# A change to a kernel

A Trainium2 kernel in raw Bass. Each change is traced through the code before it is run; then its result is given, and at the end why.

## The inputs

From the reference program:

~~~python
D_MODEL = 2048
BATCH = 1
SEQ = 128
DEPTH = 1
DEC_BATCH = 1
DEC_SEQ = 128
PAST_LEN = 128
GRID_W = 64
H_A = 8
DK_A = 128
DV_A = 128
CONV_K = 3
CHUNK = 64
H_B = 8
DQK_B = 64
DV_B = 2 * DQK_B
Q_BLOCK = 128
ROPE_BASE = 10000.0
N_GROUPS = 4
E_PER_GROUP = 8
N_EXPERTS = N_GROUPS * E_PER_GROUP
TOP_K = 2
D_FF_E = D_MODEL // 4
EPS = 1e-6
QKV_A = 2 * H_A * DK_A + H_A * DV_A
IN_SIZES = (QKV_A, H_A * DV_A, 2 * H_A, 2 * H_A, H_B * 2 * DQK_B, H_B * 2 * DQK_B, H_B * DV_B, 2 * D_MODEL)
N_IN = QKV_A + H_A * DV_A + 4 * H_A + 2 * H_B * 2 * DQK_B + H_B * DV_B + 2 * D_MODEL
F32 = jnp.float32
kernel_name = 'hybrid_deltanet_diffattn_hmoe_dit_step'
~~~

The reference program's inputs, by name, type and shape:

~~~text
x_prompt: float32 [1, 128, 2048]
x_sample: float32 [1, 128, 2048]
c: float32 [1, 2048]
state_delta: float32 [1, 1, 2, 8, 128, 128]
cache_k: float32 [1, 1, 8, 128, 128]
cache_v: float32 [1, 1, 8, 128, 128]
c_ctx: float32 [2048]
w_ada: float32 [1, 2048, 12288]
b_ada: float32 [1, 12288]
norm_mix: float32 [1, 2048]
norm_ffn: float32 [1, 2048]
w_in: float32 [1, 2048, 11296]
conv_a: float32 [1, 3, 3072]
a_log: float32 [1, 2, 8]
dt_bias: float32 [1, 2, 8]
onorm_a: float32 [1, 128]
lam: float32 [1, 4, 64]
subln_b: float32 [1, 128]
w_up_a: float32 [1, 1024, 2048]
w_up_b: float32 [1, 1024, 2048]
w_o: float32 [1, 2048, 2048]
w_rg: float32 [1, 2048, 4]
b_rg: float32 [1, 4]
w_re: float32 [1, 2048, 32]
b_re: float32 [1, 32]
w_e_gate: float32 [1, 32, 2048, 512]
w_e_up: float32 [1, 32, 2048, 512]
w_e_down: float32 [1, 32, 512, 2048]
norm_final: float32 [2048]
~~~

## The kernel

This version passes the check below. Parts that the changes do not touch are left out, as marked.

~~~python
from contextlib import ExitStack
import numpy as np
import concourse.bass as bass
from concourse import mybir
F32 = mybir.dt.float32
I32 = mybir.dt.int32
ALU = mybir.AluOpType
ACT = mybir.ActivationFunctionType
AX = mybir.AxisListType.X
P = 128
NP = 2
D = 2048
KT = D // P
H = 8
HD = H * P
GW = 64
NG, EG = 4, 8
NE = NG * EG
FF = 512
EPS = 1e-6
LAM_INIT = 0.2
SLOTS = 8
SW = 2048
CAP = 64
PAIRS = NE // 2
MAX_SLABS = NP * P // CAP
LEVELS = 7
QKV_A = 3 * HD
R_IN = 4
R_BG = R_IN + 7
BG_ADA = [3, 3, 4, 4, 2, 2, 5, 5]
R_GM = R_BG + 16
R_UPA, R_UPB, R_O, R_MOE = R_GM + 8, R_GM + 10, R_GM + 12, R_GM + 16
HW = SW // 2
UNITS = 96
C_ID, C_ONE, C_U, C_SU, C_IOTA, C_SEL, C_COS, C_SIN, C_TIE, C_THR, C_SEL2 = (
    0, 128, 256, 512, 640, 704, 960, 1024, 1088, 1096, 1099)
C_N = 1104
A_CONV, A_GATE, A_QB, A_OBT, A_OAT, A_TMP, A_N = 0, 6144, 8192, 14336, 16384, 18432, 24324
# ... lines 40 to 53 left out
    for half, pos in enumerate((i // GW, i % GW)):
# ... lines 55 to 61 left out
    lv = np.zeros((P, LEVELS, 2, P), np.float32)
# ... lines 63 to 69 left out
def program(nc, x_prompt, x_sample, c, state_delta, cache_k, cache_v, c_ctx, w_ada, b_ada, norm_mix, norm_ffn,
# ... lines 71 to 74 left out
    with ctx:
        sb = lambda name, *shape, dt=F32: ctx.enter_context(nc.sbuf_tensor(name, [P, *shape], dt))
        sem = lambda name: ctx.enter_context(nc.semaphore(name))
        ring = sb("ring", SLOTS, SW)
        hT = sb("hT", KT, NP * P)
        gate_rows = sb("gate_rows", 2, D)
        cst = sb("cst", C_N)
        arena = sb("arena", A_N)
        silu_cT = sb("silu_cT", KT, 32)
        cT = sb("cT", NP, KT)
        vecT = sb("vecT", P)
        cw = sb("cw", 3, 24)
# ... lines 87 to 90 left out
        alog = sb("alog", 16)
# ... lines 92 to 97 left out
        ba = sb("ba", NP, 32)
        sc = sb("sc", 2, 48)
        beta = sb("beta", NP, 16)
# ... lines 101 to 104 left out
        lam_t = sb("lam_t", 8)
# ... lines 106 to 109 left out
        ps = ctx.enter_context(nc.psum_tensor("ps", [P, 8, 512], F32))
        ident = cst[:, C_ID:C_ID + P]
        ones = cst[:, C_ONE:C_ONE + P]
        U = [cst[:, C_U + d * P:C_U + (d + 1) * P] for d in range(2)]
# ... lines 114 to 116 left out
        def ar(at, n):
            return arena[:, at:at + n]
        def heads(ap):
            return ap.rearrange("p (h d) -> p h d", d=P)
        def per_head(ap, n=P):
            return ap.unsqueeze(2).to_broadcast([P, ap.shape[1], n])
        def over_heads(ap, m=H):
            return ap.unsqueeze(1).to_broadcast([P, m, ap.shape[1]])
        def banks(a, n):
            return ps[:, a:a + n, :].rearrange("p b n -> p (b n)")
# ... lines 127 to 130 left out
        convT = ar(A_CONV, 6144).rearrange("p (m t) -> p m t", t=NP * P)
        gateS = ar(A_GATE, 2048).rearrange("p (a n) -> p a n", a=NP)
        qkvb = ar(A_QB, 6144).rearrange("p (s a n) -> p s a n", s=3, a=NP)
        obT = ar(A_OBT, 2048).rearrange("p (h t) -> p h t", t=NP * P)
        oaT = ar(A_OAT, 2048).rearrange("p (h t) -> p h t", t=NP * P)
        slot_full = [sem(f"slot_full{j}") for j in range(SLOTS)]
        slot_used = [sem(f"slot_used{j}") for j in range(SLOTS)]
        round_done = slot_used[SLOTS - 1]
# ... lines 139 to 149 left out
        xn_ready = sem("xn_ready")
        xn_turned = sem("xn_turned")
        hT_saved = sem("hT_saved")
        ba_done = sem("ba_done")
        ba_saved = sem("ba_saved")
        conv_mid = sem("conv_mid")
        in_saved = sem("in_saved")
        conv_done = sem("conv_done")
        dve_step = sem("dve_step")
        act_step = sem("act_step")
        kv_out = sem("kv_out")
        bag_exp = sem("bag_exp")
        bag_dve = sem("bag_dve")
        bag_ready = sem("bag_ready")
# ... lines 164 to 195 left out
        dl_M = sem("dl_M")
        dl_X = sem("dl_X")
        dl_Xs = sem("dl_Xs")
        dl_Y = sem("dl_Y")
        dl_T = sem("dl_T")
        dl_S0 = sem("dl_S0")
        dl_S0r = sem("dl_S0r")
        dl_R = sem("dl_R")
# ... lines 204 to 264 left out
        E_, Aqk, At, X_, T_, Tt = (heads(ar(A_QB + n * 1024, 1024)) for n in range(6))
        M_, V_, O_, K_ = (heads(ar(A_TMP + n * 1024, 1024)) for n in range(4))
        lvl = ar(A_TMP + 4096, LEVELS * 256).rearrange("p (n d i) -> p n d i", n=LEVELS, d=2)
# ... lines 268 to 288 left out
        def router(*shape):
            n = int(np.prod(shape))
            rt_at[0] += n
            t = rt[:, rt_at[0] - n:rt_at[0]]
            return t.rearrange("p (a b) -> p a b", a=shape[0]) if len(shape) > 1 else t
# ... lines 294 to 309 left out
        IN_COLS = [0, 1024, 2048, 3072, 4128, 5152, 6176]
        GM_COL = 7200
# ... lines 312 to 314 left out
            def load(j, r, dst, src):
                if r > 0:
                    sp.wait_ge(slot_used[j], r)
                sp.dma_start(dst, src).then_inc(slot_full[j], 16)
# ... lines 319 to 374 left out
        def _(pe):
            def full(j, r):
                pe.wait_ge(slot_full[j], 16 * (r + 1))
            def turn_norm(n):
                src = (xin, xn2)[n]
                for b in range(8):
                    for kk in range(2):
                        for p in range(NP):
                            last = pe.transpose(ps[:, b, (2 * kk + p) * P:(2 * kk + p + 1) * P],
                                                src[:, p, (2 * b + kk) * P:(2 * b + kk + 1) * P], ident)
                    last.then_inc(xn_turned, 1)
# ... lines 386 to 388 left out
            def turn_mod(s):
                pe.wait_ge(ada_saved, s + 1)
                for k in range(KT):
                    last = pe.matmul(ps[:, 4 * s, 2 * k:2 * k + 2], ada_rows[:, s, k * P:(k + 1) * P], sel2,
                                     start=True, stop=True)
                last.then_inc(mod_turned, 1)
            pe.wait_ge(silu_ready, 2)
            for s in range(2):
                if s == 1:
                    pe.wait_ge(vec_saved, 3)
                for q in range(4):
                    for j in range(4):
                        full((4 * q + j) % SLOTS, 2 * s + q // 2)
                    for n in range(4):
                        for j in range(4):
# ... lines 404 to 407 left out
                            if n == 3:
                                mm.then_inc(slot_used[k % SLOTS], 1)
                if s == 1:
                    turn_mod(0)
# ... lines 412 to 415 left out
            turn_norm(0)
            pe.wait_ge(hT_saved, 8)
            pe.wait_ge(small_in, 16 * 10)
            for p in range(NP):
                for k in range(KT):
                    mm = pe.matmul(ps[:, 7, 32 * p:32 * p + 32], hT[:, k, p * P:(p + 1) * P], w_ba[:, k, :],
                                   start=(k == 0), stop=(k == KT - 1))
            mm.then_inc(ba_done, 1)
            def in_group(n, r, turned):
                b0 = 4 * (n % 2)
                for j in range(SLOTS):
                    full(j, r)
                    w = ring[:, j, :].rearrange("p (k n) -> p k n", k=2)
                    for kk in range(2):
                        k = 2 * j + kk
                        if turned:
                            for m in range(8):
                                mm = pe.matmul(ps[:, b0 + m // 2, 256 * (m % 2):256 * (m % 2) + 256],
                                               w[:, kk, m * P:(m + 1) * P], hT[:, k, :],
                                               start=(k == 0 and m % 2 == 0), stop=(k == KT - 1),
                                               skip_group_check=True)
                        else:
                            for p in range(NP):
                                for h in range(2):
                                    mm = pe.matmul(ps[:, b0 + 2 * p + h, :], hT[:, k, p * P:(p + 1) * P],
                                                   w[:, kk, h * 512:(h + 1) * 512], start=(k == 0), stop=(k == KT - 1))
                    mm.then_inc(slot_used[j], 1)
                return mm
            for n in range(7):
                if n == 1:
                    pe.wait_ge(ba_saved, 1)
                if n >= 2:
                    pe.wait_ge(in_saved, n - 1)
                in_group(n, R_IN + n, n < 3)
            unit = [0]
            def stream(n):
                for u in range(unit[0], min(unit[0] + n, UNITS)):
                    grp, part = (u // 4, u % 4) if u < 32 else (8 + (u - 32) // 8, (u - 32) % 8)
                    b0 = 4 + 2 * (grp % 2)
                    if part == 0:
                        if grp == 0:
                            pe.wait_ge(in_saved, 6)
                        elif grp == 1:
                            pe.wait_ge(in_saved, 7)
                        else:
                            pe.wait_ge(bg_saved, grp - 1)
                        if 2 <= grp < 6:
                            pe.wait_ge(bg_kept, grp - 1)
                    if grp < 8:
                        for j in range(4):
                            full((4 * part + j) % SLOTS, R_BG + 2 * grp + part // 2)
                        for n2 in range(2):
                            for j in range(4):
                                k = 4 * part + j
                                mm = pe.matmul(ps[32 * j:32 * j + 32, b0 + n2, :], silu_cT[:, k, :],
                                               ring[:, k % SLOTS, n2 * 512:(n2 + 1) * 512], start=(part == 0),
                                               stop=(part == 3), tile_position=(0, 32 * j))
                                if n2 == 1:
                                    mm.then_inc(slot_used[k % SLOTS], 1)
                        if part == 2 and 1 <= grp < 5:
                            pe.wait_ge(bg_saved, grp)
                            for k in range(8):
                                mm = pe.matmul(ps[:, 4 + 2 * ((grp - 1) % 2), 2 * k:2 * k + 2],
                                               row_q[:, grp - 1, k * P:(k + 1) * P], sel2, start=True, stop=True)
                            mm.then_inc(bg_turned, 1)
                    else:
                        full(part, R_GM + grp - 8)
                        w = ring[:, part, 0:HW].rearrange("p (k n) -> p k n", k=2)
                        for kk in range(2):
                            for p in range(NP):
                                k = 2 * part + kk
                                mm = pe.matmul(ps[:, b0 + p, :], hT[:, k, p * P:(p + 1) * P], w[:, kk, :],
                                               start=(k == 0), stop=(k == KT - 1))
                        mm.then_inc(slot_used[part], 1)
                unit[0] += n
# ... lines 491 to 567 left out
            def each_head(bank, lhs, rhs):
                for h in range(H):
                    mm = pe.matmul(ps[:, bank + h // 4, (h % 4) * P:(h % 4 + 1) * P], lhs(h), rhs(h),
                                   start=True, stop=True)
                return mm
            for p in range(NP):
# ... lines 574 to 585 left out
                for d in range(2):
# ... lines 587 to 590 left out
                    for b in range(2):
                        mm = pe.matmul(ps[:, b, :], ones, At[:, 4 * b:4 * b + 4, :], start=True, stop=True)
                    mm.then_inc(dl_gcb, 1)
                    for b in range(2):
                        pe.matmul(ps[:, 2 + b, :], ones, Aqk[:, 4 * b:4 * b + 4, :], start=True, stop=True)
                    pe.wait_ge(dl_diff, n + 1)
                    each_head(0, kTh, kTh).then_inc(dl_gram, 1)
                    stream(1)
                    pe.wait_ge(dl_A, 2 * n + 1)
                    each_head(0, kTh, qTh).then_inc(dl_gram, 1)
                    if p == 1:
                        pe.wait_ge(dl_A, 2 * n + 1)
                        pe.wait_ge(s0_in, 16 * (d + 1))
                        each_head(2, kTh, lambda h: K_[:, h, :]).then_inc(dl_S0, 1)
                        pe.wait_ge(dl_A, 2 * n + 2)
                        each_head(0, qTh, lambda h: K_[:, h, :]).then_inc(dl_S0, 1)
                        stream(1)
                        pe.wait_ge(dl_S0r, 2 * d + 2)
                    else:
                        pe.wait_ge(dl_A, 2 * n + 2)
                    for lv in range(LEVELS):
                        pe.wait_ge(dl_M, LEVELS * n + lv + 1)
                        each_head(0, lambda h: M_[:, h, :], lambda h: ident if lv == 0 else T_[:, h, :]).then_inc(dl_X, 1)
                        if lv:
                            pe.wait_ge(dl_Xs, (LEVELS - 1) * n + lv)
                            if lv < LEVELS - 1:
                                each_head(2, lambda h: Tt[:, h, :], lambda h: X_[:, h, :])
                            each_head(0, lambda h: X_[:, h, :], lambda h: Tt[:, h, :]).then_inc(dl_Y, 1)
                        stream(1)
                    pe.wait_ge(dl_T, n + 1)
                    pe.wait_ge(dl_R, n + 1)
                    each_head(2, lambda h: Tt[:, h, :], lambda h: E_[:, h, :]).then_inc(dl_V, 1)
                    stream(1)
                    pe.wait_ge(dl_Vs, n + 1)
                    each_head(0, lambda h: Aqk[:, h, :], lambda h: M_[:, h, :]).then_inc(dl_O, 1)
                    if p == 0:
                        stream(1)
                        pe.wait_ge(dl_Vd, d + 1)
                        each_head(2, lambda h: K_[:, h, :], lambda h: X_[:, h, :]).then_inc(dl_S, 1)
                stream(2)
                pe.wait_ge(dl_on, p + 1)
# ... lines 632 to 634 left out
            def spread_gate(n, first, bank, done):
                for p in range(NP):
                    if first + p > 0:
                        pe.wait_ge(gt_saved, first + p)
                    for b in range(4):
                        last = pe.matmul(ps[:, bank + b, :], sel_row[p], gate_rows[:, n, b * 512:(b + 1) * 512],
                                         start=True, stop=True)
                    last.then_inc(done, 1)
                    stream(2)
# ... lines 644 to 712 left out
            def gather(half, t):
                if half == 0:
                    pe.wait_ge(mo_P, t)
                for k in range(8 * half, 8 * half + 8):
                    for p in range(NP):
                        mm = pe.matmul(ps[:, 3 + k // 4, (k % 4) * P:(k % 4 + 1) * P], h2[:, p, k * P:(k + 1) * P],
                                       onehot[:, p, :], start=(p == 0), stop=(p == 1))
                mm.then_inc(mo_gath, 1)
            def scatter(v):
                pe.wait_ge(mo_dns, v)
                pe.wait_ge(mo_PTs, v)
                for j in range(8):
                    if j >= 4:
                        pe.wait_ge(mo_ys, v * 8 + (j - 3))
                    pe.matmul(ps[:, 3 + j % 4, :], ohT[:, j // 4, :], oe[:, (j % 4) * 512:(j % 4 + 1) * 512],
                              start=True, stop=True).then_inc(mo_y, 1)
            def expand(part, v):
                for q in range(4):
                    for e in range(2):
                        pe.wait_ge(slot_full[2 * q + e], (v * 3 + (R_MOE - 3 + part + 1)) * 16)
                    for kk in range(4):
                        for e in range(2):
                            k = 4 * q + kk
                            mm = pe.matmul(ps[CAP * e:CAP * e + CAP, part, :], hg[:, k, CAP * e:CAP * e + CAP],
                                           ring[:, 2 * q + e, kk * 512:(kk + 1) * 512],
                                           start=(k == 0), stop=(k == KT - 1))
                            if kk == 3:
                                mm.then_inc(slot_used[2 * q + e], 1)
# ... lines 741 to 778 left out
        def _(dve):
            count = [0]
            def step(ins):
                ins.then_inc(dve_step, 1)
                count[0] += 1
                dve.wait_ge(dve_step, count[0])
            tt, ts, stt, red = dve.tensor_tensor, dve.tensor_scalar, dve.scalar_tensor_tensor, dve.tensor_reduce
            MUL, ADD, SUB, MAX, EQ = ALU.mult, ALU.add, ALU.subtract, ALU.max, ALU.is_equal
            roots = [0]
            def rsqrt_mean(ssq, out, n):
                w = ssq.shape[1]
                ts(ms[:, 0:w], ssq, 1.0 / n, EPS, MUL, ADD).then_inc(ms_ready, 1)
                roots[0] += 1
                dve.wait_ge(root_ready, roots[0])
                step(dve.reciprocal(out, rs[:, 0:w]))
# ... lines 794 to 808 left out
            def scaled_gain(n):
                gain = vecT[:, 96 + 16 * n:112 + 16 * n].unsqueeze(2).to_broadcast([P, KT, NP])
                step(stt(modA[:, n, :, :], mod[:, 3 * n + 1, :, :], 1.0, gain, ADD, MUL))
            scaled_gain(0)
            def modulate(n):
                for b in range(8):
                    out = hT[:, 2 * b:2 * b + 2, :].rearrange("p k (a t) -> p (k a) t", a=NP)
                    a = modA[:, n, 2 * b:2 * b + 2, :].rearrange("p k a -> p (k a)")
                    s = mod[:, 3 * n, 2 * b:2 * b + 2, :].rearrange("p k a -> p (k a)")
                    dve.wait_ge(xn_turned, 8 * n + b + 1)
                    step(tt(out, heads(ps[:, b, :]), per_head(a), MUL))
                    tt(out, out, per_head(s), ADD).then_inc(hT_saved, 1)
            modulate(0)
            dve.wait_ge(ba_done, 1)
            dve.tensor_copy(ba[:, :, :], ps[:, 7, 0:64].rearrange("p (a n) -> p a n", a=NP)).then_inc(ba_saved, 1)
            dve.wait_ge(ba_saved, 1)
            dve.wait_ge(small_in, 16 * 10)
# ... lines 826 to 832 left out
            step(red(lam_t[:, 1:2], lamv[:, 2, :], AX, ADD))
            step(ts(subln[:, :], subln[:, :], 1.0 - LAM_INIT, None, MUL))
            stt(sp_, al, -1.0, al, MUL, MAX).then_inc(bag_dve, 1)
            def conv(n):
                dve.wait_ge(conv_mid, n + 1)
                for m in range(8):
                    src = ps[:, 4 * (n % 2) + m // 2, 256 * (m % 2):256 * (m % 2) + 256].rearrange("p (a t) -> p a t", a=NP)
                    dst = convT[:, 8 * n + m, :].rearrange("p (a t) -> p a t", a=NP)
                    step(stt(dst[:, :, 1:P], src[:, :, 0:P - 1], cw[:, 0, 8 * n + m:8 * n + m + 1], dst[:, :, 1:P], MUL, ADD))
                    last = stt(dst[:, :, 0:P - 1], src[:, :, 1:P], cw[:, 2, 8 * n + m:8 * n + m + 1], dst[:, :, 0:P - 1], MUL, ADD)
                last.then_inc(in_saved, 1)
            for n in range(3):
                conv(n)
            dve.wait_ge(bag_exp, 1)
            step(ts(sc[:, :, 0:32], sc[:, :, 0:32], 1.0, None, ADD))
            step(tt(lam_t[:, 2:3], lam_t[:, 0:1], lam_t[:, 1:2], SUB))
            step(ts(lam_t[:, 2:3], lam_t[:, 2:3], LAM_INIT, None, ADD))
            dve.reciprocal(beta[:, :, :], sg_).then_inc(bag_dve, 1)
            dve.wait_ge(bag_exp, 2)
            step(stt(al, al, 0.0, sp_, MAX, ADD))
            step(stt(g[:, :, :], al, -1.0, over_heads(alog[:, :], NP), MUL, MUL))
            dve.tensor_copy(sc[:, 0, 32:33], g[:, 0, 0:1]).then_inc(bag_ready, 1)
            for p in range(NP):
                nk = 1 + p
                dve.wait_ge(in_saved, 7)
                if p == 1:
                    dve.wait_ge(at_pT, 1)
# ... lines 860 to 873 left out
                K = nk * P
# ... lines 875 to 878 left out
                for r in range(nk):
# ... lines 880 to 884 left out
                    tt(c5[:, :, hn * r:hn * (r + 1), :], scores, mx3.unsqueeze(3).to_broadcast([P, 2, hn, K]),
                       SUB).then_inc(at_cent, 1)
                dve.wait_ge(at_exp, p + 1)
                step(red(den[:, :], c4, AX, ADD))
                step(dve.reciprocal(den[:, :], den[:, :]))
                step(ts(den[:, 8:16], den[:, 8:16], lam_t[:, 2:3], None, MUL))
                step(tt(c4, c4, per_head(den[:, :], K), MUL))
                tt(c4[:, 0:8, :], c4[:, 0:8, :], c4[:, 8:16, :], SUB).then_inc(at_prob, 1)
                dve.wait_ge(at_o_saved, p + 1)
                step(tt(o_sq, o_b, o_b, MUL))
                step(red(mx[:, 0:8], heads(o_sq), AX, ADD))
                rsqrt_mean(mx[:, 0:8], den[:, 0:8], P)
                step(tt(heads(o_b), heads(o_b), per_head(den[:, 0:8]), MUL))
                tt(heads(o_b), heads(o_b), over_heads(subln[:, :]), MUL).then_inc(at_on, 1)
            dve.wait_ge(conv_done, 3)
            dve.wait_ge(at_scores, 3)
            dve.wait_ge(kv_out, 32)
            dve.wait_ge(at_oT, 2)
# ... lines 903 to 911 left out
            step(dve.tensor_copy(gc[:, :], ps[:, 0, 0:48]))
            tt(gc[:, 32:48], gc[:, 32:48], gc[:, 0:16], SUB).then_inc(gc_saved, 1)
            dve.wait_ge(gc_saved, 1)
            dve.wait_ge(gc_exp, 1)
            dve.wait_ge(lv_in, 16)
            for p in range(NP):
                for d in range(2):
# ... lines 919 to 935 left out
                    step(tt(At, heads(banks(0, 2)), E_, MUL))
                    tt(At, At, heads(banks(2, 2)), MUL).then_inc(dl_A, 1)
                    dve.wait_ge(dl_gram, 2 * n + 2)
                    tt(Aqk, heads(banks(0, 2)), E_, MUL).then_inc(dl_A, 1)
                    dve.wait_ge(dl_A, 2 * n + 2)
                    if p == 0:
                        dve.wait_ge(tok_saved, 1)
                        tt(E_, V_, per_head(beta[:, p, hd]), MUL).then_inc(dl_R, 1)
                    else:
                        egcp = per_head(egc[:, 16 + 8 * d:24 + 8 * d])
                        dve.wait_ge(tok_saved, 2)
                        dve.wait_ge(dl_S0, 2 * d + 1)
                        tt(E_, heads(banks(2, 2)), egcp, MUL).then_inc(dl_S0r, 1)
                        dve.wait_ge(dl_S0r, 2 * d + 1)
                        step(tt(E_, V_, E_, SUB))
                        tt(E_, E_, per_head(beta[:, p, hd]), MUL).then_inc(dl_R, 1)
                        dve.wait_ge(dl_S0, 2 * d + 2)
                        if d == 0:
                            tt(O_, heads(banks(0, 2)), egcp, MUL).then_inc(dl_S0r, 1)
                        else:
                            step(tt(M_, heads(banks(0, 2)), egcp, MUL))
                            tt(O_, O_, M_, ADD).then_inc(dl_S0r, 1)
                        dve.wait_ge(dl_S0r, 2 * d + 2)
                    if n in (1, 2):
                        dve.wait_ge(st_out, 16 * n)
                    for lv in range(LEVELS):
                        tt(M_, At, over_heads(lvl[:, lv, d, :]), MUL).then_inc(dl_M, 1)
                        dve.wait_ge(dl_X, LEVELS * n + lv + 1)
                        if lv == 0:
                            dve.wait_ge(dl_M, LEVELS * n + 1)
                            tt(T_, over_heads(ident), heads(banks(0, 2)), SUB)
                            step(tt(Tt, over_heads(ident), M_, SUB))
                        else:
                            dve.wait_ge(dl_Y, (LEVELS - 1) * n + lv)
                            if lv < LEVELS - 1:
                                tt(T_, T_, heads(banks(2, 2)), SUB)
                                step(tt(Tt, Tt, heads(banks(0, 2)), SUB))
                            else:
                                tt(Tt, Tt, heads(banks(0, 2)), SUB).then_inc(dl_T, 1)
                    if p == 0:
                        dve.wait_ge(dl_Vs, n + 1)
                        tt(X_, M_, per_head(egl[:, hd]), MUL).then_inc(dl_Vd, 1)
                    dve.wait_ge(dl_O, n + 1)
                    if n == 0:
# ... lines 980 to 987 left out
                step(tt(O_, O_, over_heads(onorm[:, :]), MUL))
                tt(O_, O_, heads(gateS[:, p, :]), MUL).then_inc(dl_on, 1)
                if p == 0:
                    dve.wait_ge(dl_oT, 1)
            def spread(n, first, bank, dst):
                for p in range(NP):
                    dve.wait_ge(gt_done, first + p + 1)
                    dve.wait_ge(gt_in, 16 * (first + 2))
                    tt(dst[:, p, :], dst[:, p, :], banks(bank, 4), ADD).then_inc(gt_saved, 1)
            spread(0, 0, 0, gt_b)
            dve.wait_ge(bg_kept, 4)
# ... lines 999 to 1038 left out
            def first_max(out, vals, top, t, n):
                step(red(top, vals, AX, MAX))
                step(tt(t, vals, per_head(top, n), EQ))
                step(tt(t, t, over_heads(cst[:, C_TIE:C_TIE + n], NP), MUL))
                step(red(r_tm, t, AX, MAX))
                step(tt(out, t, per_head(r_tm, n), EQ))
# ... lines 1045 to 1093 left out
            def one_hots(at, t):
                pos4 = r_pos[:, :, bass.ds(at, 2)].unsqueeze(3).to_broadcast([P, NP, 2, CAP])
                comb4 = r_comb[:, :, bass.ds(at, 2)].unsqueeze(3).to_broadcast([P, NP, 2, CAP])
                tt(oh4, iota4, pos4, EQ).then_inc(mo_oh, 1)
                dve.wait_ge(mo_oh, t)
                tt(ohc4, oh4, comb4, MUL).then_inc(mo_P, 1)
            def gathered_back(v):
                dve.wait_ge(mo_ys, v * 8)
                for j in range(8):
                    dve.wait_ge(mo_y, v * 8 + (j - 7))
                    tt(yacc_b[:, j, :], yacc_b[:, j, :], ps[:, 3 + j % 4, :], ADD).then_inc(mo_ys, 1)
# ... lines 1105 to 1135 left out
        def _(act):
            A = act.activation
            roots = [0]
            def root(w):
                roots[0] += 1
                act.wait_ge(ms_ready, roots[0])
                A(rs[:, 0:w], ms[:, 0:w], ACT.Sqrt).then_inc(root_ready, 1)
            def bcast(row):
                return row.partition_broadcast(P)
            act.dma_start(cst[:, :], consts).then_inc(boot_in, 16)
            for p, src in enumerate((c_ctx, c[0])):
                act.dma_start(cT[:, p, :], src.rearrange("(p k) -> p k", k=KT)).then_inc(boot_in, 16)
            act.dma_start(vec_rows[0:96, :], b_ada[0].rearrange("(r q) -> r q", q=P)).then_inc(boot_in, 16)
            act.dma_start(vec_rows[96:112, :], norm_mix[0].rearrange("(r q) -> r q", q=P)).then_inc(boot_in, 16)
# ... lines 1150 to 1156 left out
            for dst, src in ((alog[:, :], a_log[0].rearrange("a h -> (a h)")), (dtb[:, :], dt_bias[0].rearrange("a h -> (a h)")),
                             (lamv[:, :, :].rearrange("p a b -> p (a b)"), lam[0].rearrange("a h -> (a h)")),
                             (onorm[:, :], onorm_a[0]), (subln[:, :], subln_b[0]),
                             (b_rt[:, 0:NG], b_rg[0]), (b_rt[:, NG:], b_re[0])):
                act.dma_start(dst, bcast(src)).then_inc(small_in, 16)
            act.wait_ge(boot_in, 16 * 9)
            act.wait_ge(vec_saved, 1)
            for p in range(NP):
                A(silu_cT[:, :, p], cT[:, p, :], ACT.Silu).then_inc(silu_ready, 1)
            for p in range(NP):
                A(ar(8192 + 2048 * p, 2048), xin[:, p, :], ACT.Square, accum_out=mx[:, p:p + 1]).then_inc(ssq_ready, 1)
            root(2)
            for s in range(2):
                act.wait_ge(round_done, 2 * s + 2)
                A(ada_rows[:, s, :], banks(4 * s, 4), ACT.Copy).then_inc(ada_saved, 1)
            act.wait_ge(hT_saved, 8)
            act.dma_start(heads(cv), cache_v[0, 0].rearrange("h t d -> t h d")).then_inc(at_in, 16)
            act.wait_ge(vec_saved, 3)
            for n in range(3):
                act.wait_ge(round_done, R_IN + n + 1)
                for m in range(8):
                    last = A(convT[:, 8 * n + m, :], ps[:, 4 * (n % 2) + m // 2, 256 * (m % 2):256 * (m % 2) + 256],
                             ACT.Identity, scale=cw[:, 1, 8 * n + m:8 * n + m + 1])
                last.then_inc(conv_mid, 1)
                act.wait_ge(in_saved, n + 1)
                y = convT[:, 8 * n:8 * n + 8, :].rearrange("p m t -> p (m t)")
                A(y, y, ACT.Silu).then_inc(conv_done, 1)
            act.wait_ge(round_done, R_IN + 4)
            A(gateS.rearrange("p a n -> p (a n)"), banks(4, 4), ACT.Silu).then_inc(in_saved, 1)
            act.wait_ge(bag_dve, 1)
            A(sc[:, 0, 0:32].rearrange("p (a n) -> p a n", a=NP), ba[:, :, 0:16], ACT.Exp, scale=-1.0)
            A(sc[:, 1, 0:32], sc[:, 1, 0:32], ACT.Exp, scale=-1.0)
            A(alog[:, :], alog[:, :], ACT.Exp)
            A(lam_t[:, 0:2], lam_t[:, 0:2], ACT.Exp).then_inc(bag_exp, 1)
            act.wait_ge(bag_dve, 2)
            A(sc[:, 1, 0:32], sc[:, 1, 0:32], ACT.Ln).then_inc(bag_exp, 1)
            for n in range(4, 7):
                act.wait_ge(round_done, R_IN + n + 1)
                A(qkvb[:, n - 4, :, :].rearrange("p a n -> p (a n)"), banks(4 * (n % 2), 4), ACT.Copy).then_inc(in_saved, 1)
            act.wait_ge(in_saved, 7)
            act.dma_start(new_k[0, 0].rearrange("h t d -> t h d"), heads(qkvb[:, 1, 0, :])).then_inc(kv_out, 16)
            act.dma_start(new_v[0, 0].rearrange("h t d -> t h d"), heads(qkvb[:, 2, 0, :])).then_inc(kv_out, 16)
            unit = [0]
            def keep(n):
                for u in range(unit[0], min(unit[0] + n, UNITS)):
                    grp, part = (u // 4, u % 4) if u < 32 else (8 + (u - 32) // 8, (u - 32) % 8)
                    if grp < 8 and part == 2 and 1 <= grp < 5:
                        act.wait_ge(bg_turned, grp)
                        half = (grp - 1) % 2
                        A(mod[:, 3 + (grp - 1) // 2, 8 * half:8 * half + 8, :].rearrange("p k a -> p (k a)"),
                          ps[:, 4 + 2 * ((grp - 1) % 2), 0:16], ACT.Copy).then_inc(bg_kept, 1)
                    if grp < 8 and part == 3:
                        act.wait_ge(round_done, R_BG + 2 * grp + 2)
                        A(row_q[:, grp % 4, :], banks(4 + 2 * (grp % 2), 2), ACT.Copy).then_inc(bg_saved, 1)
                    elif grp >= 8 and part == 7:
                        act.wait_ge(round_done, R_GM + grp - 8 + 1)
                        A(ring[:, grp - 8, HW:SW], banks(4 + 2 * (grp % 2), 2), ACT.Copy).then_inc(bg_saved, 1)
                unit[0] += n
            keep(1)
            for p in range(NP):
                nk = 1 + p
                if p == 1:
                    act.wait_ge(at_on, 1)
                    act.dma_start(heads(ck), cache_k[0, 0].rearrange("h t d -> t h d")).then_inc(at_in, 16)
                t0 = 2 * p
                act.wait_ge(at_turned, t0 + 1)
                A(qT.rearrange("p h t -> p (h t)"), banks(0, 2), ACT.Copy).then_inc(at_saved, 1)
                act.wait_ge(at_turned, t0 + 2)
                A(kT.rearrange("p h t -> p (h t)"), banks(2, 2), ACT.Copy).then_inc(at_saved, 1)
# ... lines 1226 to 1285 left out
            def load_gate_bias(section, dst):
                for p in range(NP):
                    act.dma_start(dst[:, p, :], bcast(b_ada[0, section * D:(section + 1) * D])).then_inc(gt_in, 16)
# ... lines 1289 to 1313 left out
            def save_gathered(half, t):
                act.wait_ge(mo_gath, t * 2 + (half - 1))
                A(hg[:, 8 * half:8 * half + 8, :].rearrange("p k s -> p (k s)"), banks(3 + 2 * half, 2),
                  ACT.Copy).then_inc(mo_gaths, 1)
# ... lines 1318 to 1341 left out
_INS = ['x_prompt', 'x_sample', 'c', 'state_delta', 'cache_k', 'cache_v', 'c_ctx', 'w_ada', 'b_ada', 'norm_mix',
        'norm_ffn', 'w_in', 'conv_a', 'a_log', 'dt_bias', 'onorm_a', 'lam', 'subln_b', 'w_up_a', 'w_up_b', 'w_o',
        'w_rg', 'b_rg', 'w_re', 'b_re', 'w_e_gate', 'w_e_up', 'w_e_down', 'norm_final']
_OUTS = [(1, P, D), (1, P, D), (1, 1, 2, H, P, P), (1, 1, H, P, P), (1, 1, H, P, P)]
def kernel(**inputs):
# ... lines 1347 to 1352 left out
    for name, a in given.items():
        arrays[f"in_{name}_dram"] = a
        args.append(nc.dram_tensor(f"in_{name}_dram", a.shape, mybir.dt.from_np(a.dtype), kind="ExternalInput").ap())
    for i, shape in enumerate(_OUTS):
        args.append(nc.dram_tensor(f"out_{i}_dram", shape, F32, kind="ExternalOutput").ap())
# ... lines 1358 to 1361 left out
~~~

## The check

Each version is built for the chip and then run in the instruction-level simulator with its race detector on. The run must end, and the outputs must be finite and agree with the reference within bounds. A version can fail by a data race, a semaphore race, a deadlock, NaN or inf, wrong values, a read of memory that it has not written, or a refusal by the build. The simulator fills memory that was never written with NaN and refuses most reads of bytes that still belong to an earlier tile.

## Change 1, to the kernel above

~~~diff
--- before.py
+++ after.py
@@ -3,6 +3,7 @@
 import concourse.bass as bass
 from concourse import mybir
 F32 = mybir.dt.float32
+F32R = mybir.dt.float32r
 I32 = mybir.dt.int32
 ALU = mybir.AluOpType
 ACT = mybir.ActivationFunctionType
@@ -77,8 +78,14 @@
         sem = lambda name: ctx.enter_context(nc.semaphore(name))
         ring = sb("ring", SLOTS, SW)
         hT = sb("hT", KT, NP * P)
+        with nc.sbuf_tensor("w_hi", [P, 2, 1024], F32R) as w_hi, nc.sbuf_tensor("w_lo", [P, 2, 1024], F32R) as w_lo:
+            pass
         gate_rows = sb("gate_rows", 2, D)
         cst = sb("cst", C_N)
+        with nc.sbuf_tensor("arena_start", [P, A_OBT], F32), \
+                nc.sbuf_tensor("hT_hi", [P, KT, NP * P], F32R) as hT_hi, \
+                nc.sbuf_tensor("hT_lo", [P, KT, NP * P], F32R) as hT_lo:
+            pass
         arena = sb("arena", A_N)
         silu_cT = sb("silu_cT", KT, 32)
         cT = sb("cT", NP, KT)
@@ -150,6 +157,11 @@
         xn_ready = sem("xn_ready")
         xn_turned = sem("xn_turned")
         hT_saved = sem("hT_saved")
+        hi_x = sem("hi_x")
+        lo_x = sem("lo_x")
+        hi_w = sem("hi_w")
+        lo_w = sem("lo_w")
+        even_used = sem("even_used")
         ba_done = sem("ba_done")
         ba_saved = sem("ba_saved")
         conv_mid = sem("conv_mid")
@@ -197,6 +209,8 @@
         dl_X = sem("dl_X")
         dl_Xs = sem("dl_Xs")
         dl_Y = sem("dl_Y")
+        dl_Yt = sem("dl_Yt")
+        dl_Tt = sem("dl_Tt")
         dl_T = sem("dl_T")
         dl_S0 = sem("dl_S0")
         dl_S0r = sem("dl_S0r")
@@ -421,32 +435,38 @@
                     mm = pe.matmul(ps[:, 7, 32 * p:32 * p + 32], hT[:, k, p * P:(p + 1) * P], w_ba[:, k, :],
                                    start=(k == 0), stop=(k == KT - 1))
             mm.then_inc(ba_done, 1)
-            def in_group(n, r, turned):
+            def in_group(n, turned):
                 b0 = 4 * (n % 2)
                 for j in range(SLOTS):
-                    full(j, r)
-                    w = ring[:, j, :].rearrange("p (k n) -> p k n", k=2)
                     for kk in range(2):
                         k = 2 * j + kk
-                        if turned:
-                            for m in range(8):
-                                mm = pe.matmul(ps[:, b0 + m // 2, 256 * (m % 2):256 * (m % 2) + 256],
-                                               w[:, kk, m * P:(m + 1) * P], hT[:, k, :],
-                                               start=(k == 0 and m % 2 == 0), stop=(k == KT - 1),
-                                               skip_group_check=True)
+                        if n == 0 and kk == 0:
+                            pe.wait_ge(lo_x, j + 1)
+                        pe.wait_ge(lo_w, KT * n + k + 1)
+                        terms = ((w_hi, hT_hi), (w_hi, hT_lo), (w_lo, hT_hi))
+                        for t, (w, x) in enumerate(terms):
+                            if turned:
+                                for m in range(8):
+                                    mm = pe.matmul(ps[:, b0 + m // 2, 256 * (m % 2):256 * (m % 2) + 256],
+                                                   w[:, kk, m * P:(m + 1) * P], x[:, k, :],
+                                                   start=(k == 0 and t == 0 and m % 2 == 0),
+                                                   stop=(k == KT - 1 and t == 2), skip_group_check=True)
+                            else:
+                                for p in range(NP):
+                                    for h in range(2):
+                                        mm = pe.matmul(ps[:, b0 + 2 * p + h, :], x[:, k, p * P:(p + 1) * P],
+                                                       w[:, kk, h * 512:(h + 1) * 512], start=(k == 0 and t == 0),
+                                                       stop=(k == KT - 1 and t == 2))
+                        if kk == 0:
+                            mm.then_inc(even_used, 1)
                         else:
-                            for p in range(NP):
-                                for h in range(2):
-                                    mm = pe.matmul(ps[:, b0 + 2 * p + h, :], hT[:, k, p * P:(p + 1) * P],
-                                                   w[:, kk, h * 512:(h + 1) * 512], start=(k == 0), stop=(k == KT - 1))
-                    mm.then_inc(slot_used[j], 1)
-                return mm
+                            mm.then_inc(slot_used[j], 1)
             for n in range(7):
                 if n == 1:
                     pe.wait_ge(ba_saved, 1)
                 if n >= 2:
                     pe.wait_ge(in_saved, n - 1)
-                in_group(n, R_IN + n, n < 3)
+                in_group(n, n < 3)
             unit = [0]
             def stream(n):
                 for u in range(unit[0], min(unit[0] + n, UNITS)):
@@ -610,14 +630,17 @@
                         pe.wait_ge(dl_A, 2 * n + 2)
                     for lv in range(LEVELS):
                         pe.wait_ge(dl_M, LEVELS * n + lv + 1)
+                        if lv:
+                            pe.wait_ge(dl_T, (LEVELS - 1) * n + lv)
                         each_head(0, lambda h: M_[:, h, :], lambda h: ident if lv == 0 else T_[:, h, :]).then_inc(dl_X, 1)
+                        stream(1)
                         if lv:
                             pe.wait_ge(dl_Xs, (LEVELS - 1) * n + lv)
+                            pe.wait_ge(dl_Tt, LEVELS * n + lv)
                             if lv < LEVELS - 1:
-                                each_head(2, lambda h: Tt[:, h, :], lambda h: X_[:, h, :])
-                            each_head(0, lambda h: X_[:, h, :], lambda h: Tt[:, h, :]).then_inc(dl_Y, 1)
-                        stream(1)
-                    pe.wait_ge(dl_T, n + 1)
+                                each_head(0, lambda h: Tt[:, h, :], lambda h: X_[:, h, :]).then_inc(dl_Y, 1)
+                            each_head(2, lambda h: X_[:, h, :], lambda h: Tt[:, h, :]).then_inc(dl_Yt, 1)
+                    pe.wait_ge(dl_Tt, LEVELS * (n + 1))
                     pe.wait_ge(dl_R, n + 1)
                     each_head(2, lambda h: Tt[:, h, :], lambda h: E_[:, h, :]).then_inc(dl_V, 1)
                     stream(1)
@@ -833,25 +856,40 @@
             step(red(lam_t[:, 1:2], lamv[:, 2, :], AX, ADD))
             step(ts(subln[:, :], subln[:, :], 1.0 - LAM_INIT, None, MUL))
             stt(sp_, al, -1.0, al, MUL, MAX).then_inc(bag_dve, 1)
-            def conv(n):
-                dve.wait_ge(conv_mid, n + 1)
-                for m in range(8):
-                    src = ps[:, 4 * (n % 2) + m // 2, 256 * (m % 2):256 * (m % 2) + 256].rearrange("p (a t) -> p a t", a=NP)
-                    dst = convT[:, 8 * n + m, :].rearrange("p (a t) -> p a t", a=NP)
-                    step(stt(dst[:, :, 1:P], src[:, :, 0:P - 1], cw[:, 0, 8 * n + m:8 * n + m + 1], dst[:, :, 1:P], MUL, ADD))
-                    last = stt(dst[:, :, 0:P - 1], src[:, :, 1:P], cw[:, 2, 8 * n + m:8 * n + m + 1], dst[:, :, 0:P - 1], MUL, ADD)
-                last.then_inc(in_saved, 1)
-            for n in range(3):
-                conv(n)
-            dve.wait_ge(bag_exp, 1)
-            step(ts(sc[:, :, 0:32], sc[:, :, 0:32], 1.0, None, ADD))
-            step(tt(lam_t[:, 2:3], lam_t[:, 0:1], lam_t[:, 1:2], SUB))
-            step(ts(lam_t[:, 2:3], lam_t[:, 2:3], LAM_INIT, None, ADD))
-            dve.reciprocal(beta[:, :, :], sg_).then_inc(bag_dve, 1)
-            dve.wait_ge(bag_exp, 2)
-            step(stt(al, al, 0.0, sp_, MAX, ADD))
-            step(stt(g[:, :, :], al, -1.0, over_heads(alog[:, :], NP), MUL, MUL))
-            dve.tensor_copy(sc[:, 0, 32:33], g[:, 0, 0:1]).then_inc(bag_ready, 1)
+            def conv(n, b):
+                dve.wait_ge(conv_mid, 4 * n + b + 1)
+                for m in (2 * b, 2 * b + 1):
+                    conv_taps(n, m)
+            def conv_taps(n, m):
+                src = ps[:, 4 * (n % 2) + m // 2, 256 * (m % 2):256 * (m % 2) + 256].rearrange("p (a t) -> p a t", a=NP)
+                dst = convT[:, 8 * n + m, :].rearrange("p (a t) -> p a t", a=NP)
+                step(stt(dst[:, :, 1:P], src[:, :, 0:P - 1], cw[:, 0, 8 * n + m:8 * n + m + 1], dst[:, :, 1:P], MUL, ADD))
+                last = stt(dst[:, :, 0:P - 1], src[:, :, 1:P], cw[:, 2, 8 * n + m:8 * n + m + 1], dst[:, :, 0:P - 1], MUL, ADD)
+                if m == 7:
+                    last.then_inc(in_saved, 1)
+            def bag():
+                dve.wait_ge(bag_exp, 1)
+                step(ts(sc[:, :, 0:32], sc[:, :, 0:32], 1.0, None, ADD))
+                step(tt(lam_t[:, 2:3], lam_t[:, 0:1], lam_t[:, 1:2], SUB))
+                step(ts(lam_t[:, 2:3], lam_t[:, 2:3], LAM_INIT, None, ADD))
+                dve.reciprocal(beta[:, :, :], sg_).then_inc(bag_dve, 1)
+                dve.wait_ge(bag_exp, 2)
+                step(stt(al, al, 0.0, sp_, MAX, ADD))
+                step(stt(g[:, :, :], al, -1.0, over_heads(alog[:, :], NP), MUL, MUL))
+                dve.tensor_copy(sc[:, 0, 32:33], g[:, 0, 0:1]).then_inc(bag_ready, 1)
+            for n in range(7):
+                for k in range(KT):
+                    j, kk = k // 2, k % 2
+                    if n == 0 and kk == 0:
+                        dve.wait_ge(hi_x, j + 1)
+                        tt(hT_lo[:, k:k + 2, :], hT[:, k:k + 2, :], hT_hi[:, k:k + 2, :].bitcast(F32), SUB).then_inc(lo_x, 1)
+                    dve.wait_ge(hi_w, KT * n + k + 1)
+                    tt(w_lo[:, kk, :], ring[:, j, kk * 1024:(kk + 1) * 1024], w_hi[:, kk, :].bitcast(F32),
+                       SUB).then_inc(lo_w, 1)
+                    if 1 <= n <= 3 and k % 4 == 3:
+                        conv(n - 1, k // 4)
+                if n == 4:
+                    bag()
             for p in range(NP):
                 nk = 1 + p
                 dve.wait_ge(in_saved, 7)
@@ -896,7 +934,7 @@
                 rsqrt_mean(mx[:, 0:8], den[:, 0:8], P)
                 step(tt(heads(o_b), heads(o_b), per_head(den[:, 0:8]), MUL))
                 tt(heads(o_b), heads(o_b), over_heads(subln[:, :]), MUL).then_inc(at_on, 1)
-            dve.wait_ge(conv_done, 3)
+            dve.wait_ge(conv_done, 6)
             dve.wait_ge(at_scores, 3)
             dve.wait_ge(kv_out, 32)
             dve.wait_ge(at_oT, 2)
@@ -958,20 +996,26 @@
                         dve.wait_ge(dl_S0r, 2 * d + 2)
                     if n in (1, 2):
                         dve.wait_ge(st_out, 16 * n)
+                    def block_mask(lv):
+                        tt(M_, At, over_heads(lvl[:, lv, d, :]), MUL).then_inc(dl_M, 1)
+                    block_mask(0)
                     for lv in range(LEVELS):
-                        tt(M_, At, over_heads(lvl[:, lv, d, :]), MUL).then_inc(dl_M, 1)
                         dve.wait_ge(dl_X, LEVELS * n + lv + 1)
                         if lv == 0:
+                            tt(T_, over_heads(ident), heads(banks(0, 2)), SUB).then_inc(dl_T, 1)
                             dve.wait_ge(dl_M, LEVELS * n + 1)
-                            tt(T_, over_heads(ident), heads(banks(0, 2)), SUB)
-                            step(tt(Tt, over_heads(ident), M_, SUB))
-                        else:
-                            dve.wait_ge(dl_Y, (LEVELS - 1) * n + lv)
-                            if lv < LEVELS - 1:
-                                tt(T_, T_, heads(banks(2, 2)), SUB)
-                                step(tt(Tt, Tt, heads(banks(0, 2)), SUB))
-                            else:
-                                tt(Tt, Tt, heads(banks(0, 2)), SUB).then_inc(dl_T, 1)
+                            tt(Tt, over_heads(ident), M_, SUB).then_inc(dl_Tt, 1)
+                            dve.wait_ge(dl_Tt, LEVELS * n + 1)
+                            block_mask(1)
+                            continue
+                        if lv < LEVELS - 1:
+                            block_mask(lv + 1)
+                            dve.wait_ge(dl_Y, (LEVELS - 2) * n + lv)
+                            dve.wait_ge(dl_T, (LEVELS - 1) * n + lv)
+                            tt(T_, T_, heads(banks(0, 2)), SUB).then_inc(dl_T, 1)
+                        dve.wait_ge(dl_Yt, (LEVELS - 1) * n + lv)
+                        dve.wait_ge(dl_Tt, LEVELS * n + lv)
+                        tt(Tt, Tt, heads(banks(2, 2)), SUB).then_inc(dl_Tt, 1)
                     if p == 0:
                         dve.wait_ge(dl_Vs, n + 1)
                         tt(X_, M_, per_head(egl[:, hd]), MUL).then_inc(dl_Vd, 1)
@@ -1172,27 +1216,50 @@
             act.wait_ge(hT_saved, 8)
             act.dma_start(heads(cv), cache_v[0, 0].rearrange("h t d -> t h d")).then_inc(at_in, 16)
             act.wait_ge(vec_saved, 3)
-            for n in range(3):
-                act.wait_ge(round_done, R_IN + n + 1)
-                for m in range(8):
-                    last = A(convT[:, 8 * n + m, :], ps[:, 4 * (n % 2) + m // 2, 256 * (m % 2):256 * (m % 2) + 256],
-                             ACT.Identity, scale=cw[:, 1, 8 * n + m:8 * n + m + 1])
-                last.then_inc(conv_mid, 1)
-                act.wait_ge(in_saved, n + 1)
-                y = convT[:, 8 * n:8 * n + 8, :].rearrange("p m t -> p (m t)")
+            def tail(g, b):
+                if b == 0:
+                    act.wait_ge(round_done, R_IN + g + 1)
+                if g < 3:
+                    for m in (2 * b, 2 * b + 1):
+                        last = A(convT[:, 8 * g + m, :], ps[:, 4 * (g % 2) + b, 256 * (m % 2):256 * (m % 2) + 256],
+                                 ACT.Identity, scale=cw[:, 1, 8 * g + m:8 * g + m + 1])
+                    last.then_inc(conv_mid, 1)
+                else:
+                    cols = slice(512 * (b % 2), 512 * (b % 2) + 512)
+                    dst = gateS[:, b // 2, cols] if g == 3 else qkvb[:, g - 4, b // 2, cols]
+                    ins = A(dst, ps[:, 4 * (g % 2) + b, :], ACT.Silu if g == 3 else ACT.Copy)
+                    if b == 3:
+                        ins.then_inc(in_saved, 1)
+            def conv_silu(g, half):
+                act.wait_ge(in_saved, g + 1)
+                y = convT[:, 8 * g + 4 * half:8 * g + 4 * half + 4, :].rearrange("p m t -> p (m t)")
                 A(y, y, ACT.Silu).then_inc(conv_done, 1)
-            act.wait_ge(round_done, R_IN + 4)
-            A(gateS.rearrange("p a n -> p (a n)"), banks(4, 4), ACT.Silu).then_inc(in_saved, 1)
-            act.wait_ge(bag_dve, 1)
-            A(sc[:, 0, 0:32].rearrange("p (a n) -> p a n", a=NP), ba[:, :, 0:16], ACT.Exp, scale=-1.0)
-            A(sc[:, 1, 0:32], sc[:, 1, 0:32], ACT.Exp, scale=-1.0)
-            A(alog[:, :], alog[:, :], ACT.Exp)
-            A(lam_t[:, 0:2], lam_t[:, 0:2], ACT.Exp).then_inc(bag_exp, 1)
-            act.wait_ge(bag_dve, 2)
-            A(sc[:, 1, 0:32], sc[:, 1, 0:32], ACT.Ln).then_inc(bag_exp, 1)
-            for n in range(4, 7):
-                act.wait_ge(round_done, R_IN + n + 1)
-                A(qkvb[:, n - 4, :, :].rearrange("p a n -> p (a n)"), banks(4 * (n % 2), 4), ACT.Copy).then_inc(in_saved, 1)
+            for n in range(7):
+                for k in range(KT):
+                    j, kk = k // 2, k % 2
+                    if n == 0 and kk == 0:
+                        act.wait_ge(hT_saved, j + 1)
+                        A(hT_hi[:, k:k + 2, :], hT[:, k:k + 2, :], ACT.Copy).then_inc(hi_x, 1)
+                    act.wait_ge(slot_full[j], 16 * (R_IN + n + 1))
+                    if kk == 0 and n + k > 0:
+                        act.wait_ge(even_used, 8 * n + j)
+                    elif kk == 1 and n + j > 0:
+                        act.wait_ge(slot_used[(j - 1) % SLOTS], R_IN + n + (1 if j else 0))
+                    A(w_hi[:, kk, :], ring[:, j, kk * 1024:(kk + 1) * 1024], ACT.Copy).then_inc(hi_w, 1)
+                    if n >= 1 and k % 4 == 1:
+                        tail(n - 1, k // 4)
+                    if 2 <= n <= 4 and k in (2, 4):
+                        conv_silu(n - 2, k // 2 - 1)
+                if n == 4:
+                    act.wait_ge(bag_dve, 1)
+                    A(sc[:, 0, 0:32].rearrange("p (a n) -> p a n", a=NP), ba[:, :, 0:16], ACT.Exp, scale=-1.0)
+                    A(sc[:, 1, 0:32], sc[:, 1, 0:32], ACT.Exp, scale=-1.0)
+                    A(alog[:, :], alog[:, :], ACT.Exp)
+                    A(lam_t[:, 0:2], lam_t[:, 0:2], ACT.Exp).then_inc(bag_exp, 1)
+                    act.wait_ge(bag_dve, 2)
+                    A(sc[:, 1, 0:32], sc[:, 1, 0:32], ACT.Ln).then_inc(bag_exp, 1)
+            for b in range(4):
+                tail(6, b)
             act.wait_ge(in_saved, 7)
             act.dma_start(new_k[0, 0].rearrange("h t d -> t h d"), heads(qkvb[:, 1, 0, :])).then_inc(kv_out, 16)
             act.dma_start(new_v[0, 0].rearrange("h t d -> t h d"), heads(qkvb[:, 2, 0, :])).then_inc(kv_out, 16)
~~~

### Trace

1. The diff, in order.
- `F32R` is added.
- `w_hi`, `w_lo` ([P,2,1024], F32R) are allocated and released before `gate_rows`.
- `hT_hi`, `hT_lo` ([P,16,256], F32R) are allocated behind an `A_OBT` spacer and released before `arena`.
- Seven semaphores are new: `hi_x`, `lo_x`, `hi_w`, `lo_w`, `even_used`, `dl_Yt`, `dl_Tt`.
- PE `in_group` runs three terms per k-tile.
- The PE level loop swaps banks 0-1 and 2-3 for the two products and moves `stream(1)`.
- DVE `conv` goes bank by bank. `bag` becomes a function. A 7x16 split loop makes the low parts.
- The `conv_done` wait becomes 6.
- The DVE level loop masks one level ahead.
- ACT gets a 7x16 loop with `tail` and `conv_silu`.

2. Placement. `w_hi` and `w_lo` are 8192 B each, 16384 B together, which is exactly `gate_rows` (2*2048*4). `hT_hi` covers arena floats 14336 to 18432 (obT, oaT). `hT_lo` covers 18432 to 22528, below `A_N` 24324. `convT`, `gateS` and `qkvb` end at 14336, so the groups' outputs do not meet the splits. Does anything else live there during the groups? The `cv` DMA starts after `hT_saved` 8, and the definitions of `cv`, `w_ba` and `xin` are left out, so this stays a residual risk. The attention's scratch on DVE waits for `in_saved` 7, and group 6 is read by `tail` only after `round_done`, so PE has then finished with `hT_hi` and `hT_lo`.

3. Operands. The high parts come from an ACT Copy into F32R, and the low parts from a DVE subtract into F32R. DVE reads the high part back with `.bitcast(F32)`. Shapes agree: [P,2,256] for x and [P,1024] for w. Both matmul operands are F32R in SBUF, with moving widths 256 or 512, within one bank. Dropping only lo*lo keeps the product close to fp32.

4. Start flags. In the turned case, `start` holds for k=0, t=0, even m. It clears the whole bank's bits, and odd m then finds clear bits and overwrites, as the Trainium skill's PSUM page says of the zero region. In the other case each output fills a bank and starts once. Terms t=1 and t=2 accumulate.

5. Can ACT overwrite `w_hi[kk]` too early?
- n=0, k=0 and k=1 need no wait.
- n=0, k=2 (j=1) waits `even_used >= 1`, the use at k=0.
- n=0, k=3 waits `slot_used[0] >= 5`; round 4 of slot 0 gives 5, the use at k=1.
- n=3, k=0 waits `even_used >= 24`, all of groups 0-2. k=1 waits `slot_used[7] >= 7`, the end of group 2.
- n=6, k=15 waits `slot_used[6] >= 11`, the use at k=13.

PE's use follows `lo_w`, so DVE's read of the old high part is also finished. DVE's write of `w_lo[kk]` follows the new `hi_w`, behind the same PE use.

6. Ring slots: PE no longer reads them here, and `full` is gone. Who orders the reload? ACT waits `slot_full[j] >= 16*(R_IN+n+1)`, DVE waits `hi_w`, PE waits `lo_w = 16n+k+1`, and `slot_used[j]` is raised after the odd tile. SP's `wait_ge(slot_used[j], r)` therefore follows both readers. DVE's read of the ring follows the DMA through ACT. This closes.

7. x split: ACT waits `hT_saved`, then raises `hi_x` to j+1. DVE waits for that and raises `lo_x`. PE waits `lo_x >= j+1` at even k of n=0. All eight pairs are produced, before the matching `lo_w`.

8. Group tails and cycles.
- At n=1, k=1, ACT emits `hi_w` 18, then `tail(0,0)` waits `round_done` 5, which needs only group 0's low parts, already issued by DVE.
- `conv_mid` becomes 1 to 4 at k=1,5,9,13; DVE waits for them at k=3,7,11,15. `in_saved` reaches 1 after `lo_w` 32.
- PE group 2 waits `in_saved` 1, which needs nothing from group 2. ACT at n=2, k=2 waits the same value.
- At n=4, `conv_silu(2,·)` waits `in_saved` 3 at k=2; `tail(3,3)` raises it to 4 at k=13. DVE's third increment is thus ordered before ACT's fourth.
- Group 6 waits `in_saved` 5, from `tail(4,3)` at n=5.

No cycle appears.

9. Banks. `tail(g,b)` reads bank 4(g%2)+b while PE fills the other four. DVE's conv on bank b follows `conv_mid`, and ACT is by then on a later bank. For g>=3, bank b maps to p=b//2, half b%2, matching PE's `b0 + 2 * p + h`. Bank 7's `ba` is read before group 1 by `ba_saved`.

10. The gate functions. ACT after n=4 waits `bag_dve` 1, raised by DVE before its loop. Its second wait needs DVE's `bag()` after n=4, which needs `hi_w` 80 and `bag_exp` 1, both already raised. `conv_done` gets 2 per group, 6 in all, matching the new wait. Other waits on it would be in left-out lines.

11. Level loop counts. Per n: `dl_M` 7, `dl_X` 7, `dl_T` 6 (levels 0-5), `dl_Tt` 7, `dl_Y` 5 (levels 1-5), `dl_Yt` 6. The waits use 5n+lv for `dl_Y`, 6n+lv for `dl_T` and `dl_Yt`, and 7n+lv for `dl_Tt`. For n=1, lv=1: `dl_Y` 6, `dl_T` 7, `dl_Tt` 8, `dl_Yt` 7, each the first of the new pass. The final PE wait 7(n+1) matches.

12. Is `M_` overwritten while read? `block_mask(1)` follows `dl_X` for level 0 and the `dl_Tt` wait for DVE's own read. `block_mask(lv + 1)` follows `dl_X` for lv, when PE has finished reading `M_`. At lv=5 it writes the last mask; none is written at 6. ACT's later copy into `M_` follows `dl_V`.

13. Bank reuse. X at lv writes banks 0-1 after `dl_T` 6n+lv, when DVE has read the previous product there. Y overwrites X after `dl_Xs`. Banks 2-3 are rewritten after `dl_Tt` 7n+lv, when DVE has subtracted them. DVE may read banks 0-1 while PE writes 2-3, which are different banks. `dl_V` on bank 2 follows `dl_Tt` 7(n+1). `dl_O` on banks 0-1 follows the last `dl_Xs`. The formulas are preserved: `T_` takes Tt.T X, and `Tt` takes X.T Tt.

14. Writes to `T_`, `Tt`, `X_`. `T_` at lv follows `dl_Y`, after PE's X read. `Tt` follows `dl_Yt`, the last PE read. ACT's next `X_` write follows a `dl_X` that PE issues after Yt. DVE's read-after-write on each has its own wait.

15. `stream(1)` now runs before the `dl_Xs` wait. Could it block ACT? At part 0 it waits for the save of the group two before, which belongs to an earlier `keep`. The total of units is unchanged. ACT's calls in this loop are left out, but an earlier PE unit only makes `keep` ready sooner.

16. Weighing. No printed line gives a failure. The riskiest new access is ACT's rewrite of `w_hi[kk]` under PE, closed by `act.wait_ge(even_used, 8 * n + j)` and the `slot_used[(j - 1) % SLOTS]` wait. What remains is the overlay with unseen arena users such as `cv`. The forecast is a pass.

Verdict before the run: it passes the check (chance of passing: 80 in 100).

### Result

The version passed the check.

## Why change 1 passed

A near version failed with a data race:

~~~text
PsumBankConflict: PSUM bank conflict (core 0): Activation READ(ps) and the earlier DVE READ(ps) both use PSUM bank 0, partitions 0-31, and nothing orders them: the earlier instruction is DVE instruction #63 and engine Activation is only synchronized with DVE instructions through #61.
[cut]
~~~

From that version to this one (the hunks that bear on the fault; 4 others are left out):

~~~diff
--- before.py
+++ after.py
@@ -852,6 +857,9 @@
             step(ts(subln[:, :], subln[:, :], 1.0 - LAM_INIT, None, MUL))
             stt(sp_, al, -1.0, al, MUL, MAX).then_inc(bag_dve, 1)
-            def conv(n, m):
-                dve.wait_ge(conv_mid, 8 * n + m + 1)
+            def conv(n, b):
+                dve.wait_ge(conv_mid, 4 * n + b + 1)
+                for m in (2 * b, 2 * b + 1):
+                    conv_taps(n, m)
+            def conv_taps(n, m):
                 src = ps[:, 4 * (n % 2) + m // 2, 256 * (m % 2):256 * (m % 2) + 256].rearrange("p (a t) -> p a t", a=NP)
                 dst = convT[:, 8 * n + m, :].rearrange("p (a t) -> p a t", a=NP)
@@ -879,6 +887,6 @@
                     tt(w_lo[:, kk, :], ring[:, j, kk * 1024:(kk + 1) * 1024], w_hi[:, kk, :].bitcast(F32),
                        SUB).then_inc(lo_w, 1)
-                    if 1 <= n <= 3 and kk == 1:
-                        conv(n - 1, j)
+                    if 1 <= n <= 3 and k % 4 == 3:
+                        conv(n - 1, k // 4)
                 if n == 4:
                     bag()
@@ -1203,15 +1217,17 @@
             act.dma_start(heads(cv), cache_v[0, 0].rearrange("h t d -> t h d")).then_inc(at_in, 16)
             act.wait_ge(vec_saved, 3)
-            def tail(g, j):
-                if j == 0:
+            def tail(g, b):
+                if b == 0:
                     act.wait_ge(round_done, R_IN + g + 1)
                 if g < 3:
-                    A(convT[:, 8 * g + j, :], ps[:, 4 * (g % 2) + j // 2, 256 * (j % 2):256 * (j % 2) + 256],
-                      ACT.Identity, scale=cw[:, 1, 8 * g + j:8 * g + j + 1]).then_inc(conv_mid, 1)
-                elif j % 2 == 0:
-                    b, cols = j // 2, slice(512 * (j // 2 % 2), 512 * (j // 2 % 2) + 512)
+                    for m in (2 * b, 2 * b + 1):
+                        last = A(convT[:, 8 * g + m, :], ps[:, 4 * (g % 2) + b, 256 * (m % 2):256 * (m % 2) + 256],
+                                 ACT.Identity, scale=cw[:, 1, 8 * g + m:8 * g + m + 1])
+                    last.then_inc(conv_mid, 1)
+                else:
+                    cols = slice(512 * (b % 2), 512 * (b % 2) + 512)
                     dst = gateS[:, b // 2, cols] if g == 3 else qkvb[:, g - 4, b // 2, cols]
                     ins = A(dst, ps[:, 4 * (g % 2) + b, :], ACT.Silu if g == 3 else ACT.Copy)
-                    if j == 6:
+                    if b == 3:
                         ins.then_inc(in_saved, 1)
             def conv_silu(g, half):
@@ -1231,6 +1247,6 @@
                         act.wait_ge(slot_used[(j - 1) % SLOTS], R_IN + n + (1 if j else 0))
                     A(w_hi[:, kk, :], ring[:, j, kk * 1024:(kk + 1) * 1024], ACT.Copy).then_inc(hi_w, 1)
-                    if n >= 1 and kk == 1:
-                        tail(n - 1, j)
+                    if n >= 1 and k % 4 == 1:
+                        tail(n - 1, k // 4)
                     if 2 <= n <= 4 and k in (2, 4):
                         conv_silu(n - 2, k // 2 - 1)
~~~

The easiest place to break is the PSUM bank shared by two conv chunks, m = 2b and 2b+1. In this version `tail(g, b)` has ACT read both halves of bank 4*(g%2)+b before `last.then_inc(conv_mid, 1)`. DVE starts on that bank only after `dve.wait_ge(conv_mid, 4 * n + b + 1)`. ACT's next tail read is in the next bank. PE is filling the other four banks, and it returns to these only after `pe.wait_ge(in_saved, n - 1)`.

The near version raised `conv_mid` after each chunk and DVE waited for `8 * n + m + 1`. After chunk 0, DVE could read columns 0 to 255 of bank 0 while ACT's next call read columns 256 to 511 of the same bank. For each chunk `conv_mid` orders ACT before DVE, and nothing made ACT wait for those DVE reads. The message names exactly this kind of pair: an Activation read and an earlier DVE read of bank 0, unordered. Chunks 0 and 1 are the likely pair; the message does not name the lines.

The deciding rule is in the message and in the Trainium skill's PSUM page: two engines on one bank and quadrant collide, reads against reads included, even at disjoint columns. So the near version's overlap could harm a chip run (not run).

The trace in hindsight. Step 9 decided it: it noted that DVE's conv follows `conv_mid` when ACT is already on a later bank, though it did not say that this is why the increment comes once per bank. 

Steps 12 to 14 rested in part on left-out ACT lines: the copies into `M_` and `X_` and the increments of `dl_Xs`. Step 2 left the place of `cv` open. The pass shows that neither raised a fault in the simulator; on a chip this is not run.

To carry over. When two engines hand over PSUM in pieces smaller than a bank on the same quadrants, check that the producer-side reader has left the whole bank before the signal, or waits for the other engine's reads before it goes on in that bank, since disjoint columns and two reads still collide.
